# A change to a kernel

A Trainium2 kernel in Tile. Each change is traced through the code before it is run; then its result is given, and at the end why.

## The inputs

From the reference program:

~~~python
D_MODEL = 1024
BATCH = 1
SEQ = 256
DEPTH = 1
HEAD_DIM = 64
BRANCH_W = D_MODEL // 4
N_BRANCH = 4
N_HEADS = BRANCH_W // HEAD_DIM
SC_K = 3
SB_BLOCK = 128
SSM_GROUPS = 2
SSM_STATE = 64
SSM_CONV_K = 4
SSM_CHUNK = 256
SSM_CONV_DIM = BRANCH_W + 2 * SSM_GROUPS * SSM_STATE
MOBA_BLOCK = 256
MOBA_TOPK = 3
MOBA_QCHUNK = 128
SEQ_MULTIPLE = 256
FFN_HIDDEN = ((8 * D_MODEL + 3 * 256 - 1) // (3 * 256)) * 256
RMS_EPS = 1e-6
W_A_IN = 3 * BRANCH_W
W_B_IN = 3 * BRANCH_W
W_C_IN = BRANCH_W + SSM_CONV_DIM + N_HEADS
W_D_IN = 3 * BRANCH_W
W_G_IN = N_BRANCH * D_MODEL
IN_SPLITS = [W_A_IN, W_A_IN + W_B_IN, W_A_IN + W_B_IN + W_C_IN,
             W_A_IN + W_B_IN + W_C_IN + W_D_IN]
N_IN = W_A_IN + W_B_IN + W_C_IN + W_D_IN + W_G_IN
DEPTH_2 = 2
N_MIXERS = 2
RET_HEADS = 4
RET_QK_DIM = D_MODEL // RET_HEADS
RET_V_DIM = 2 * RET_QK_DIM
RET_QK_WIDTH = RET_HEADS * RET_QK_DIM
RET_V_WIDTH = RET_HEADS * RET_V_DIM
RET_IN_WIDTH = 2 * RET_QK_WIDTH + 2 * RET_V_WIDTH
def setup_inputs(seed=0):
    out = dict(first_inputs(seed))
    for name, value in second_inputs(seed + 1).items():
        if name != "x":
            out[name + "_2"] = value
    return out
def setup_inputs(seed=0):
    import zlib
    import numpy as np
    out = dict(_drawn_inputs(seed))
    spreads = {}
    factors = {}
    for name, (base, spread) in spreads.items():
        noise = np.random.default_rng([zlib.crc32(name.encode()), seed]).standard_normal(out[name].shape)
        drawn = base * np.exp(spread * noise) if base else spread * noise
        out[name] = __import__('jax').numpy.asarray(drawn.astype(out[name].dtype))
    for name, factor in factors.items():
        out[name] = (out[name] * factor).astype(out[name].dtype)
    return out
~~~

## The kernel

This version passes the check below. Parts that the changes do not touch are left out, as marked.

~~~python
from contextlib import ExitStack
import numpy as np
import concourse.bass as bass
import concourse.tile as tile
from concourse import mybir
from concourse._compat import with_exitstack
F32 = mybir.dt.float32
F32R = mybir.dt.float32r
I32 = mybir.dt.int32
AF = mybir.ActivationFunctionType
ALU = mybir.AluOpType
AX = mybir.AxisListType
P = 128
D = 1024
S = 256
KD = 8
FF = 2816
NFF = FF // P
E = 8
FE = 3584
NFE = FE // P
UN = 2048
UE = 42
EPS = 1e-6
NEG = -1.0e30
C_N1, C_N2, C_FG, C_MIX0, C_MIX1, C_FFN0, C_FFN1 = (8 * i for i in range(7))
C_SNG = 56
C_CA = 58
C_SCW = 64
C_SCB = 80
C_SD = 84
C_GN = 86
C_DTB = 102
C_ALOG = 106
C_RDL = 110
C_SMALL = 118
NCOL = 118 + 8 * 4 + 8 * 8
O_ID = 0
O_TLT = 128
O_IOTA = 256
O_BEF = 384
O_IO8 = 512
O_MD = 520
O_MS = 904
O_TLE = 1288
O_TGE = 1544
NCST = 1672
H_F2 = 2 * 134 + 1
@with_exitstack
def kernel_body(
    ctx: ExitStack,
    tc: tile.TileContext,
    xT_d: bass.AP,
    ws_d: bass.AP,
    cols_d: bass.AP,
    cst_d: bass.AP,
    rot_d: bass.AP,
    fnorm_d: bass.AP,
    out: bass.AP,
    stop: str = "",
    dbg: dict | None = None,
):
    nc = tc.nc
    NU = ws_d.shape[0]
    WB = 4
    HP = 300
    ZB = 1
    HU = UN // 2
    NRAW, R2N, R3N, R4N = 6, 4, 2, 1
    const = ctx.enter_context(tc.tile_pool(name="const", bufs=1))
    rawp = ctx.enter_context(tc.tile_pool(name="rawp", bufs=NRAW))
    wp = ctx.enter_context(tc.tile_pool(name="wp", bufs=WB))
    psp = ctx.enter_context(tc.tile_pool(name="psp", bufs=2, space=bass.MemoryType.PSUM))
    ctx.enter_context(tc.manual_schedule(engines={mybir.EngineType.PE, mybir.EngineType.SP}))
    def dump(name, ap):
        if dbg and name in dbg:
            nc.gpsimd.dma_start(dbg[name], ap.bitcast(F32) if ap.dtype != F32 else ap)
    raw = []
    wq = []
    nf = [0]
    def fetch(pool):
        if nf[0] < NU:
            t = pool.tile([P, UN], F32, tag="raw", name="raw")
            for h in range(2 if nf[0] == 0 else 1):
                n = HU if nf[0] == 0 else UN
                nc.sync.dma_start(t[:, h * n:(h + 1) * n], ws_d[nf[0]][:, h * n:(h + 1) * n])
                if nf[0] == 0 and h == 0:
                    for k in range(2, KD, 2):
                        nc.sync.dma_start(xT[:, k:k + 2], xT_d[:, k:k + 2])
            raw.append((t, pool))
            nf[0] += 1
    def more_room(name, n):
        pool = ctx.enter_context(tc.tile_pool(name=name, bufs=n))
        for _ in range(n):
            fetch(pool)
    half_ = [0, 0]
    def split(scales=None):
        if not raw or (half_[1] == H_F2 and scales is None):
            return
        half_[1] += 1
        r = raw[0][0][:, half_[0] * HU:(half_[0] + 1) * HU]
        wh = wp.tile([P, HU], F32R, tag="wh", name="wh")
        wl = wp.tile([P, HU], F32R, tag="wl", name="wl")
        if scales is None:
            nc.scalar.activation(out=wh, in_=r, func=AF.Copy)
            nc.vector.tensor_tensor(out=wl, in0=r, in1=wh.bitcast(F32), op=ALU.subtract)
        else:
            for t in range(2):
                o = slice(t * 512, t * 512 + 512)
                nc.scalar.activation(out=wh[:, o], in_=r[:, o], func=AF.Copy, scale=scales[:, t:t + 1])
                nc.vector.scalar_tensor_tensor(out=wl[:, o], in0=r[:, o], scalar=scales[:, t:t + 1],
                                               in1=wh[:, o].bitcast(F32), op0=ALU.mult, op1=ALU.subtract)
        wq.append((wh, wl))
        if half_[0]:
            fetch(raw.pop(0)[1])
        half_[0] ^= 1
    side = []
    def beside(gen, wait=1):
        side.append([wait, gen])
    def advance(item):
        try:
            item[0] = next(item[1]) or 1
        except StopIteration:
            side.remove(item)
    def finish_side():
        while side:
            for item in list(side):
                advance(item)
    def chain(*gens):
        for g in gens:
            yield from g()
    def half(ahead=True):
        for item in list(side):
            item[0] -= 1
            if item[0] <= 0:
                advance(item)
        if ahead:
            split()
        return wq.pop(0)
    def bank(tag="mm", shape=(P, 2, S)):
        return psp.tile(list(shape), F32, tag=tag, name=tag, bufs={"mm": 4, "sd": 2, "dn": 2}[tag])
    mm = nc.tensor.matmul
    def mm3T(ps, u, b, xh, xl, start, stop):
        wh, wl = u
        c = slice(b * P, (b + 1) * P)
        mm(ps, wh[:, c], xh, start=start, stop=False)
        mm(ps, wh[:, c], xl, start=False, stop=False)
        mm(ps, wl[:, c], xh, start=False, stop=stop)
    def unitT(xh, xl):
        ps = bank()
        for cb in range(2):
            u = half()
            for k in range(KD):
                mm3T(ps[:, cb], u, k, xh[:, k], xl[:, k], k == 0, k == KD - 1)
        return ps
    def unit_late(xh, xl, late=2):
        ps = [bank("mm", (P, S)) for _ in range(2)]
        us = []
        for cb in range(2):
            us.append(half())
            for k in range(KD - late):
                mm3T(ps[cb], us[cb], k, xh[:, k], xl[:, k], k == 0, False)
        for cb in range(2):
            for k in range(KD - late, KD):
                mm3T(ps[cb], us[cb], k, xh[:, k], xl[:, k], False, k == KD - 1)
        return ps
    def stripX(xh, xl, mid=None):
        pss = [bank("mm", (P, 512)) for _ in range(2)]
        for h in range(4):
            wh, wl = half()
            for t in range(2):
                ts_ = slice(t * P, (t + 1) * P)
                for kk in range(2):
                    k = 2 * h + kk
                    c = slice(kk * 512, (kk + 1) * 512)
                    mm(pss[t], xh[:, k, ts_], wh[:, c], start=k == 0, stop=False)
                    mm(pss[t], xl[:, k, ts_], wh[:, c], start=False, stop=False)
                    mm(pss[t], xh[:, k, ts_], wl[:, c], start=False, stop=k == KD - 1)
            if h == 1 and mid is not None:
                mid()
        return pss
    def bc2(ap):
        return ap.unsqueeze(1).to_broadcast([P, 2, S])
    xT = const.tile([P, KD, S], F32, name="xT")
    cols = const.tile([P, NCOL], F32, name="cols")
    cst = const.tile([P, O_MD], F32, name="cst")
    sm = ctx.enter_context(tc.tile_pool(name="sm", bufs=2))
    pd1 = ExitStack()
    D1 = pd1.enter_context(tc.tile_pool(name="D1", bufs=1))
    pa = ExitStack()
    A = pa.enter_context(tc.tile_pool(name="A", bufs=1))
    pm = ExitStack()
    M = pm.enter_context(tc.tile_pool(name="M", bufs=1))
    cstA = M.tile([P, NCST - O_MD], F32, name="cstA")
    nc.sync.dma_start(cols, cols_d)
    nc.sync.dma_start(xT[:, 0:2], xT_d[:, 0:2])
    for _ in range(2):
        fetch(rawp)
    nc.sync.dma_start(cst, cst_d[:, 0:O_MD])
    nc.sync.dma_start(cstA, cst_d[:, O_MD:NCST])
    for _ in range(NRAW - 2):
        fetch(rawp)
    ident = cst[:, O_ID:O_ID + P]
    tlt = cst[:, O_TLT:O_TLT + P]
    iota1 = cst[:, O_IOTA:O_IOTA + P]
    io8 = cst[:, O_IO8:O_IO8 + 8]
    before = cst[:, O_BEF:O_BEF + 2 * E * E].rearrange("p (a e f) -> p a e f", a=2, e=E)
    mdiag, mstrict, tle, tge = (cstA[:, o - O_MD:o - O_MD + n] for o, n in
                                ((O_MD, 384), (O_MS, 384), (O_TLE, 256), (O_TGE, P)))
    ones = const.tile([P, P], F32, name="ones")
    nc.vector.memset(ones, 1.0)
    def col(c, n=1):
        return cols[:, c:c + n]
    xh = const.tile([P, KD, S], F32R, name="xh")
    xl = const.tile([P, KD, S], F32R, name="xl")
    ss = const.tile([P, S], F32, name="ss")
    ss2 = D1.tile([P, S], F32, name="ss2")
    rrow2 = D1.tile([P, S], F32, name="rrow2")
    rcol = const.tile([P, 2], F32, name="rcol")
    rcol2 = const.tile([P, 2], F32, name="rcol2")
    gmix = const.tile([P, KD], F32, name="gmix")
    lg = const.tile([P, 8], F32, name="lg")
    def rsqrt(dst, var, n, scale):
        v, a = (sm.tile([P, n], F32, tag=f"rs{i}_{n}", name=f"rs{i}") for i in range(2))
        h = sm.tile([P, n], I32, tag=f"rsh_{n}", name="rsh")
        nc.vector.tensor_scalar(out=v, in0=var, scalar1=scale, scalar2=EPS, op0=ALU.mult, op1=ALU.add)
        nc.vector.tensor_scalar(out=h, in0=v.bitcast(I32), scalar1=1, scalar2=None, op0=ALU.logical_shift_right)
        y = sm.tile([P, n], F32, tag=f"rsy_{n}", name="rsy")
        nc.vector.tensor_scalar(out=y.bitcast(I32), in0=h, scalar1=-1.0, scalar2=float(0x5F3759DF), op0=ALU.mult, op1=ALU.add)
        for i in range(3):
            nc.vector.scalar_tensor_tensor(out=a, in0=y, scalar=-0.5, in1=y, op0=ALU.mult, op1=ALU.mult)
            nc.vector.tensor_tensor(out=a, in0=a, in1=v, op=ALU.mult)
            nc.vector.scalar_tensor_tensor(out=dst if i == 2 else y, in0=a, scalar=1.5, in1=y, op0=ALU.add, op1=ALU.mult)
    def log1p_exp(x, n):
        e, u, l, d, m = (sm.tile([P, n], F32, tag=f"sp{i}_{n}", name=f"sp{i}", bufs=1) for i in range(5))
# ... lines 236 to 238 left out
        nc.scalar.activation(out=l, in_=u, func=AF.Ln)
        nc.vector.tensor_scalar(out=d, in0=u, scalar1=-1.0, scalar2=None, op0=ALU.add)
        nc.vector.tensor_scalar(out=m, in0=d, scalar1=0.0, scalar2=None, op0=ALU.is_equal)
        nc.vector.tensor_tensor(out=d, in0=d, in1=m, op=ALU.add)
        nc.vector.reciprocal(out=d, in_=d)
        nc.vector.tensor_tensor(out=l, in0=l, in1=d, op=ALU.mult)
        nc.vector.tensor_tensor(out=l, in0=l, in1=m, op=ALU.add)
        nc.vector.tensor_tensor(out=l, in0=l, in1=e, op=ALU.mult)
        return l
    def colsum(ssum):
        ps = bank("sd", (P, 2, 2))
        for t in range(2):
            mm(ps[:, t], ssum[:, t * P:(t + 1) * P], ones[:, 0:2], start=True, stop=True)
        return ps[:, :, 0]
    def rms_col(dst, ssum):
        rsqrt(dst, colsum(ssum), 2, 1.0 / D)
    def to_row(srcs):
        ps = bank("sd", (P, len(srcs) * P))
        for i, c in enumerate(srcs):
            dg = sm.tile([P, P], F32, tag="dg", name="dg")
            nc.vector.tensor_scalar(out=dg, in0=ident, scalar1=c, scalar2=None, op0=ALU.mult)
            mm(ps[:, i * P:(i + 1) * P], ones, dg, start=True, stop=True)
        return ps
    def rms_row(dst, c):
        nc.vector.tensor_copy(out=dst, in_=to_row([c[:, 0:1], c[:, 1:2]]))
    def resplit(c, n, gcol, ssum=None, first=False):
        for j in range(c, c + n):
            g = gcol[:, j:j + 1]
            nc.scalar.activation(out=xh[:, j], in_=xT[:, j], func=AF.Copy, scale=g)
            nc.vector.scalar_tensor_tensor(out=xl[:, j], in0=xT[:, j], scalar=g, in1=xh[:, j].bitcast(F32),
                                           op0=ALU.mult, op1=ALU.subtract)
        if ssum is not None:
            sumsq(c, n, ssum, first)
    def sumsq(c, n, ssum, first, scale=None):
        for j in range(c, c + n):
            kw = {} if scale is None else {"scale": scale[:, j:j + 1]}
            if first and j == c:
                nc.scalar.activation(out=ssum, in_=xT[:, j], func=AF.Square, **kw)
            else:
                sq = sm.tile([P, S], F32, tag="sq", name="sq")
                nc.scalar.activation(out=sq, in_=xT[:, j], func=AF.Square, **kw)
                eng = nc.vector if j == KD - 1 else nc.gpsimd
                eng.tensor_tensor(out=ssum, in0=ssum, in1=sq, op=ALU.add)
    resplit(0, 2, col(C_N1, 8))
    split()
    for c in range(2, KD, 2):
        resplit(c, 2, col(C_N1, 8))
    for _ in range(WB - 2):
        split()
    sumsq(0, KD, ss, True)
    with pa:
        rrow = A.tile([P, S], F32, name="rrow")
        y4 = [(A.tile([P, 2, S], F32R, name=f"y{i}h"), A.tile([P, 2, S], F32R, name=f"y{i}l")) for i in range(4)]
        gate = A.tile([P, 4, 4, S], F32, name="gate")
        def evT(ps, name, out_ap=None):
            t = M.tile([P, 2, S], F32, name=name) if out_ap is None else out_ap
            nc.vector.tensor_tensor(out=t, in0=ps, in1=bc2(rrow), op=ALU.mult)
            return t
        def hilo(dst, j, src):
            h, l = dst
            nc.scalar.activation(out=h[:, j], in_=src, func=AF.Copy)
            nc.vector.tensor_tensor(out=l[:, j], in0=src, in1=h[:, j].bitcast(F32), op=ALU.subtract)
        xbc = M.tile([P, 2, 3 + S], F32, name="xbc")
        xc = M.tile([P, 4, S], F32, name="xc")
        cx = M.tile([P, 2, 2 + S], F32, name="cx")
        nc.gpsimd.memset(xbc[:, :, 0:3], 0.0)
        nc.gpsimd.memset(cx[:, :, 0:2], 0.0)
        wdt = M.tile([P, KD, 4], F32, name="wdt")
        nc.gpsimd.tensor_tensor(out=wdt, in0=col(C_SMALL, 32).rearrange("p (k c) -> p k c", c=4),
                                in1=col(C_N1, 8).unsqueeze(2).to_broadcast([P, KD, 4]), op=ALU.mult)
        tnegT = M.tile([P, 256], F32, name="tnegT")
        nc.gpsimd.tensor_scalar(out=tnegT, in0=tle, scalar1=-NEG, scalar2=NEG, op0=ALU.mult, op1=ALU.add)
        dtx = M.tile([P, 16], F32, name="dtx")
        scr = xT.rearrange("p a b -> p (a b)")
        T01 = ((0, slice(0, P)), (1, slice(P, 384)))
        def moba(j, qT, kT, vb):
# ... lines 315 to 320 left out
            p = M.tile([P, 2, 384], F32, tag="t3a", name="mb_p")
            mx = sm.tile([P, 2, 2], F32, tag="mb_m", name="mb_m")
            l = sm.tile([P, 2, 2], F32, tag="mb_l", name="mb_l")
# ... lines 324 to 341 left out
            pT = M.tile([P, 2, 384], F32, tag="t3b", name="mb_pT")
# ... lines 343 to 351 left out
        def av(j, w, vb, vo, dst):
            ps = bank("sd", (P, S))
            for e in range(2):
                o = slice(64 * e, 64 * e + 64)
                vc = slice(vo + j * P + 64 * e, vo + j * P + 64 * e + 64)
                mm(ps[o, 0:S], vb[:, 0, vc], w[:, e, 0:S], start=True, stop=False)
                mm(ps[o, P:S], vb[:, 1, vc], w[:, e, S:384], start=False, stop=True)
            hilo(dst, j, ps)
        def stick(j, qT, kT, vb):
            z = M.tile([P, 2, 384], F32, tag="t3a", name="sb_z")
            a = M.tile([P, 2, 384], F32, tag="t3b", name="sb_a")
# ... lines 363 to 384 left out
        def dt_proj():
            ps = bank("dn", (P, 2, 4))
            for t in range(2):
                for k in range(KD):
                    mm(ps[:, t], xT[:, k, t * P:(t + 1) * P], wdt[:, k], start=k == 0, stop=k == KD - 1)
            for t in range(2):
                nc.vector.scalar_tensor_tensor(out=dtx[:, 4 * t:4 * t + 4], in0=ps[:, t], scalar=rcol[:, t:t + 1],
                                               in1=col(C_DTB, 4), op0=ALU.mult, op1=ALU.add)
            nc.vector.tensor_copy(out=dtx[:, 8:16], in_=col(C_RDL, 8))
        def tap(dst, src, w):
            t = M.tile([P, S], F32, tag="tap", name="tap", bufs=2)
            nc.scalar.activation(out=t, in_=src, func=AF.Copy, scale=col(w))
            nc.gpsimd.tensor_tensor(out=dst, in0=dst, in1=t, op=ALU.add)
        def conv_s(b0):
            for b in (b0, b0 + 1):
                w = C_SCW + 4 * b
                nc.scalar.activation(out=xc[:, b], in_=xbc[:, b - b0, 3:3 + S], func=AF.Identity, scale=col(w + 3),
                                     bias=col(C_SCB + b))
                for i in range(3):
                    tap(xc[:, b], xbc[:, b - b0, i:i + S], w + i)
        def ssd(zT):
            lp = log1p_exp(dtx, 16)
            dt = M.tile([P, 2, 4], F32, name="dt")
            adt = M.tile([P, 2, 4], F32, name="adt")
            ea = sm.tile([P, 4], F32, tag="ea", name="ea", bufs=1)
# ... lines 410 to 416 left out
            adb = M.tile([P, 4, 2, P], F32, tag="s4", name="adb")
# ... lines 418 to 421 left out
            acs = M.tile([P, 2, 4], F32, name="acs")
# ... lines 423 to 470 left out
            s4 = M.tile([P, 4, S], F32, tag="s4", name="s4")
            yg, sq = s4[:, 0:2], s4[:, 2:4]
            for g in range(2):
                nc.vector.scalar_tensor_tensor(out=yg[:, g], in0=xc[:, g], scalar=col(C_SD + g), in1=ps[:, g],
                                               op0=ALU.mult, op1=ALU.add)
            nc.vector.tensor_tensor(out=yg, in0=yg, in1=zT, op=ALU.mult)
            nc.scalar.activation(out=sq, in_=yg, func=AF.Square)
            yield 2
            ps = bank("dn", (P, 4, 2))
            for g in range(2):
                for t in range(2):
                    mm(ps[:, 2 * g + t], sq[:, g, t * P:(t + 1) * P], ones[:, 0:2], start=True, stop=True)
            rg = sm.tile([P, 4], F32, tag="rg", name="rg", bufs=1)
            rsqrt(rg, ps[:, :, 0], 4, 1.0 / P)
# ... lines 485 to 491 left out
        def conva(bg):
            cv = M.tile([P, 2, S], F32, tag="xa", name="cv")
            for j in range(2):
                w = C_CA + 3 * j
                nc.gpsimd.tensor_scalar(out=cv[:, j], in0=cx[:, j, 2:2 + S], scalar1=col(w + 2), scalar2=None, op0=ALU.mult)
                for i in range(2):
                    tap(cv[:, j], cx[:, j, i:i + S], w + i)
            nc.gpsimd.tensor_tensor(out=cv, in0=cv, in1=bg, op=ALU.mult)
            for j in range(2):
                hilo(y4[0], j, cv[:, j])
# ... lines 502 to 507 left out
        vbd = M.tile([P, 2, 512], F32, name="vbd")
# ... lines 509 to 531 left out
        for i, n in enumerate(("ya", "yb", "yc", "yd")):
            dump(n, y4[i][0])
        pm.close()
        if stop == "A":
            return
        nc.sync.dma_start(xT, xT_d)
        B = pa.enter_context(tc.tile_pool(name="B", bufs=2))
        mh = B.tile([P, KD, S], F32R, name="mh", bufs=1)
        ml = B.tile([P, KD, S], F32R, name="ml", bufs=1)
        def branch(c, gt):
            u = half()
            tt = []
            for ip in range(2):
# ... lines 545 to 549 left out
                t = B.tile([P, 2, S], F32, tag=f"bt{ip}", name=f"bt{ip}")
                nc.vector.tensor_tensor(out=t, in0=ps, in1=gt[:, 2 * ip:2 * ip + 2], op=ALU.mult)
                tt.append(t)
            eng = nc.vector if c == KD - 1 else nc.gpsimd
            eng.tensor_tensor(out=tt[0], in0=tt[0], in1=tt[1], op=ALU.add)
            eng.tensor_tensor(out=tt[1][:, 0], in0=tt[0][:, 0], in1=tt[0][:, 1], op=ALU.add)
# ... lines 556 to 559 left out
        for c in range(4, KD, 2):
            gg = []
            for _ in range(2):
                g = B.tile([P, 4, S], F32, tag="gate2", name="gate2")
                for h in range(2):
                    ps = unitT(xh, xl)
                    nc.vector.tensor_tensor(out=g[:, 2 * h:2 * h + 2], in0=ps, in1=bc2(rrow), op=ALU.mult)
                    nc.scalar.activation(out=g[:, 2 * h:2 * h + 2], in_=g[:, 2 * h:2 * h + 2], func=AF.Sigmoid)
                gg.append(g)
            for i in range(2):
                branch(c + i, gg[i])
        for cc in range(4):
            c = 2 * cc
            if cc:
                pj = unitT(mh, ml)
                pj = [pj[:, 0], pj[:, 1]]
            else:
                pj = unit_late(mh, ml)
            for j in range(2):
                nc.vector.tensor_tensor(out=xT[:, c + j], in0=xT[:, c + j], in1=pj[j], op=ALU.add)
            resplit(c, 2, col(C_N2, 8), ss, c == 0)
        dump("x1", xT)
    if stop == "B":
        pd1.close()
        return
    def ffn(after):
        with ExitStack() as pf:
            H = pf.enter_context(tc.tile_pool(name="H", bufs=1))
            T = pf.enter_context(tc.tile_pool(name="T", bufs=2))
            rrow = H.tile([P, S], F32, name="rrow")
            hh = H.tile([P, NFF, S], F32R, name="hh")
            hl = H.tile([P, NFF, S], F32R, name="hl")
            def act(j, ps):
                t = T.tile([P, 2, S], F32, tag="t", name="t")
                nc.vector.tensor_tensor(out=t, in0=ps, in1=bc2(rrow), op=ALU.mult)
                s = T.tile([P, S], F32, tag="s", name="s")
                nc.scalar.activation(out=s, in_=t[:, 0], func=AF.Silu)
                eng = nc.vector if j == NFF - 1 else nc.gpsimd
                eng.tensor_tensor(out=s, in0=s, in1=t[:, 1], op=ALU.mult)
                nc.scalar.activation(out=hh[:, j], in_=s, func=AF.Copy)
                nc.vector.tensor_tensor(out=hl[:, j], in0=s, in1=hh[:, j].bitcast(F32), op=ALU.subtract)
            ps0 = unitT(xh, xl)
            rms_col(rcol, ss)
            ps1 = unitT(xh, xl)
            rms_row(rrow, rcol)
            act(0, ps0)
            act(1, ps1)
            for j in range(2, NFF):
                act(j, unitT(xh, xl))
            b = 0
            for c in range(KD):
                ps = bank("mm", (P, S))
                for j in range(NFF):
                    if b % 8 == 0:
                        u = half()
                    mm3T(ps, u, b % 8, hh[:, j], hl[:, j], j == 0, j == NFF - 1)
                    b += 1
                nc.vector.tensor_tensor(out=xT[:, c], in0=xT[:, c], in1=ps, op=ALU.add)
                after(c)
    nc.vector.tensor_tensor(out=gmix, in0=col(C_FG, 8), in1=col(C_MIX0, 8), op=ALU.mult)
    def after1(c):
        resplit(c, 1, gmix, ss, c == 0)
        sumsq(c, 1, ss2, c == 0, scale=col(C_FG, 8))
    ffn(after1)
    dump("x2", xT)
    if stop == "C":
        pd1.close()
        return
    with ExitStack() as pr:
        R = pr.enter_context(tc.tile_pool(name="R", bufs=1))
        R2 = pr.enter_context(tc.tile_pool(name="R2", bufs=2))
        rot = R.tile([P, 2, S], F32, name="rot")
        dtab = R2.tile([P, 2, 2, S], F32, tag="gs", name="dtab", bufs=1)
        nc.sync.dma_start(rot, rot_d[:, 0:2 * S].rearrange("p (a b) -> p a b", a=2))
        nc.sync.dma_start(dtab, rot_d[:, 2 * S:6 * S].rearrange("p (a b c) -> p a b c", a=2, b=2))
        yh = R.tile([P, 16, S], F32R, name="yh")
        yl = R.tile([P, 16, S], F32R, name="yl")
        dec = R.tile([P, 4, 2, S], F32, name="dec")
        sT = {}
        yn_t = {}
        def rowscale_cols():
            rms_col(rcol, ss)
            v = sm.tile([P, 2], F32, tag="rs_q2", name="rs_q2", bufs=1)
            nc.vector.tensor_tensor(out=v, in0=rcol, in1=rcol, op=ALU.mult)
            nc.vector.tensor_tensor(out=v, in0=v, in1=colsum(ss2), op=ALU.mult)
            rsqrt(rcol2, v, 2, 1.0 / D)
            nc.vector.tensor_tensor(out=rcol2, in0=rcol2, in1=rcol, op=ALU.mult)
        def rotate(ps, tag):
            a = R2.tile([P, 2, S], F32, tag="ra", name="ra", bufs=1)
            b = R2.tile([P, 2, S], F32, tag="rb", name="rb", bufs=1)
            o = R2.tile([P, 2, S], F32, tag=tag, name=tag)
            nc.vector.tensor_tensor(out=a, in0=ps, in1=bc2(rot[:, 0]), op=ALU.mult)
            nc.vector.tensor_tensor(out=b, in0=ps, in1=bc2(rot[:, 1]), op=ALU.mult)
            nc.gpsimd.tensor_tensor(out=o[:, 0], in0=a[:, 0], in1=b[:, 1], op=ALU.subtract)
            nc.gpsimd.tensor_tensor(out=o[:, 1], in0=b[:, 0], in1=a[:, 1], op=ALU.add)
            return o
        def scores(h, q, k):
            ps = bank("sd", (P, 2, S))
            for m in range(2):
                for x in range(2):
                    mm(ps[:, m], k[:, x, m * P:(m + 1) * P], q[:, x], start=x == 0, stop=x == 1)
            sT[h] = R2.tile([P, 2, S], F32, tag="sT", name="sT")
            nc.vector.scalar_tensor_tensor(out=sT[h].rearrange("p a b -> p (a b)"), in0=ps.rearrange("p a b -> p (a b)"),
                                           scalar=0.0625, in1=dec[:, h].rearrange("p a b -> p (a b)"),
                                           op0=ALU.mult, op1=ALU.mult)
            yield 1
        def ret_av(h, v):
            for t in range(2):
# ... lines 668 to 670 left out
                st = sm.tile([P, 6], F32, tag="bn", name="bn")
                mv = sm.tile([P, 2], F32, tag="mv", name="mv")
                r = sm.tile([P, 1], F32, tag="bnr", name="bnr")
# ... lines 674 to 676 left out
                yn = R2.tile([P, 512], F32, tag=f"yn{t}", name="yn")
# ... lines 678 to 694 left out
        def scores_av(h, q, k, v):
            yield from scores(h, q, k)
            yield from ret_av(h, v)
        def rows0():
            rms_row(rrow2, rcol2)
            nc.vector.tensor_tensor(out=rot, in0=rot, in1=bc2(rrow2), op=ALU.mult)
        for h in range(4):
            pq = unitT(xh, xl)
            if h == 0:
                rowscale_cols()
            else:
                q = rotate(pq, "q")
            pk = unitT(xh, xl)
            if h:
                k = rotate(pk, "k")
                beside(scores(h, q, k), 3)
            vps = stripX(xh, xl, mid=rows0 if h == 0 else None)
            if h == 0:
                q = rotate(pq, "q")
# ... lines 714 to 719 left out
            v = R2.tile([P, 2, 512], F32, tag="v", name="v", bufs=1)
            for t in range(2):
                nc.scalar.activation(out=v[:, t], in_=vps[t], func=AF.Copy, scale=rcol2[:, t:t + 1])
            if h:
                beside(ret_av(h, v), 2)
            else:
                beside(scores_av(h, q, k, v), 2)
            gps = stripX(xh, xl)
            gs = R2.tile([P, 2, 512], F32, tag="gs", name="gs", bufs=1)
            for t in range(2):
                nc.scalar.activation(out=gs[:, t], in_=gps[t], func=AF.Silu, scale=rcol2[:, t:t + 1])
                nc.vector.tensor_tensor(out=yn_t[h, t], in0=yn_t[h, t], in1=gs[:, t], op=ALU.mult)
            beside(ret_y(h), 2)
            if h == 1:
                rms_row(rrow2, rcol)
                for c in range(KD):
                    nc.vector.scalar_tensor_tensor(out=xT[:, c], in0=xT[:, c], scalar=col(C_FG + c), in1=rrow2,
                                                   op0=ALU.mult, op1=ALU.mult)
                dump("h0", xT)
        for c in range(KD):
            ps = bank("mm", (P, S))
            for j in range(16):
                if j % 8 == 0:
                    u = half()
                mm3T(ps, u, j % 8, yh[:, j], yl[:, j], j == 0, j == 15)
            nc.vector.tensor_tensor(out=xT[:, c], in0=xT[:, c], in1=ps, op=ALU.add)
            resplit(c, 1, col(C_FFN0, 8), ss, c == 0)
        dump("h1", xT)
    if stop == "D":
        pd1.close()
        return
    pd1.close()
    more_room("raw2p", R2N)
    ffn(lambda c: resplit(c, 1, col(C_MIX1, 8), ss, c == 0))
    dump("h2", xT)
    if stop == "E":
        return
    Q = ctx.enter_context(tc.tile_pool(name="Q", bufs=1))
    acc = Q.tile([P, 2, D], F32, name="acc")
    identr = Q.tile([P, P], F32R, name="identr")
    nc.gpsimd.tensor_copy(out=identr, in_=ident)
    wrg = Q.tile([P, KD, E], F32, name="wrg")
    nc.gpsimd.tensor_tensor(out=wrg, in0=col(C_SMALL + 32, 64).rearrange("p (k c) -> p k c", c=E),
                            in1=col(C_FFN1, 8).unsqueeze(2).to_broadcast([P, KD, E]), op=ALU.mult)
    th = xh.rearrange("p (t a) s -> p t (a s)", t=2)
    tl = xl.rearrange("p (t a) s -> p t (a s)", t=2)
    if R3N:
        more_room("raw3p", R3N)
    with ExitStack() as pn:
        N = pn.enter_context(tc.tile_pool(name="N", bufs=1))
        zh = N.tile([P, KD, S], F32R, name="zh")
        zl = N.tile([P, KD, S], F32R, name="zl")
        f1h, f1l = half()
        fg = {}
        FW = 258
        def along_d(g):
            f = fg[g] = [N.tile([P, 2, FW], F32R, tag=f"f{n}", name=f"f{n}", bufs=3) for n in "hl"]
# ... lines 777 to 787 left out
        def prod(dst, f, o, cs):
            for t in range(2):
                c = slice(t * 512 + cs * S, t * 512 + cs * S + S)
                mm(dst, f[0][:, t, o], f2h[:, c], start=t == 0, stop=False)
                mm(dst, f[1][:, t, o], f2h[:, c], start=False, stop=False)
                mm(dst, f[0][:, t, o], f2l[:, c], start=False, stop=t == 1)
        def along_s(g):
# ... lines 795 to 797 left out
            sn = N.tile([P, S], F32, tag="sn", name="sn", bufs=2)
            z = N.tile([P, 2, S], F32, tag="z", name="z", bufs=ZB)
# ... lines 800 to 820 left out
        for g in range(4):
            along_s(g)
        xg, xT_ = {}, [xT[:, j] for j in range(KD)]
        lps2 = [bank("sd", (P, E)) for _ in range(2)]
        def to_tok(src, c, tag):
            ps = bank(tag, (P, 2, S))
            for t in range(2):
                for b in range(2):
                    nc.tensor.transpose(ps[:, t, b * P:(b + 1) * P], src[c + b][:, t * P:(t + 1) * P], ident)
            return ps, slice(c * P, c * P + S)
        def logits(c):
            for t in range(2):
                for k in (c, c + 1):
                    mm(lps2[t], xT[:, k, t * P:(t + 1) * P], wrg[:, k], start=k == 0, stop=k == KD - 1)
        def tokens(c):
            ps, o = to_tok(xg, c, "dn")
            nc.scalar.activation(out=th[:, :, o], in_=ps, func=AF.Copy)
            nc.vector.tensor_tensor(out=tl[:, :, o], in0=ps, in1=th[:, :, o].bitcast(F32), op=ALU.subtract)
        def tok_gen(c):
            logits(c)
            tokens(c)
            yield 1
        for cc in range(4):
            ps = unit_late(zh, zl) if cc == 0 else unitT(zh, zl)
            c = 2 * cc
            for j in range(2):
                nc.vector.tensor_tensor(out=xT[:, c + j], in0=xT[:, c + j], in1=ps[:, j] if cc else ps[j], op=ALU.add)
            for j in (c, c + 1):
                xg[j] = N.tile([P, S], F32, tag="xg", name="xg", bufs=3)
                nc.scalar.activation(out=xg[j], in_=xT[:, j], func=AF.Copy, scale=col(C_FFN1 + j))
            sumsq(c, 2, ss, c == 0)
            if cc < 2:
                beside(tok_gen(c), 2)
        dump("h3", xT)
        if stop == "F":
            finish_side()
# ... lines 857 to 860 left out
        pos = Q.tile([P, 2, E], F32, name="pos")
        L = Q.tile([P, 2, E], F32, name="L")
        cnt = Q.tile([P, 2, E], F32, name="cnt")
        both = Q.tile([P, 2, E], F32, name="both")
        dif = N.tile([P, 2, E, E], F32, tag="sn", name="dif", bufs=2)
        cmpt = N.tile([P, 2, E, 2, E], F32, tag="z", name="cmpt", bufs=ZB)
# ... lines 867 to 891 left out
    gts = Q.tile([P, 2, E], F32, name="gts")
    ovi = Q.tile([P, 2], I32, name="ovi")
    def weights_of_tokens():
        sel = [Q.tile([P, 2, E], F32, name=f"sel{i}") for i in range(2)]
        w12 = [Q.tile([P, 2], F32, name=f"w{i}") for i in range(2)]
        tmp = Q.tile([P, 2, E], F32, name="tmp8")
        for i in range(2):
            nc.vector.tensor_scalar(out=sel[i], in0=cnt, scalar1=float(i), scalar2=None, op0=ALU.is_equal)
            nc.vector.tensor_tensor(out=tmp, in0=sel[i], in1=L, op=ALU.mult)
            nc.vector.tensor_reduce(out=w12[i], in_=tmp, axis=AX.X, op=ALU.add)
        nc.vector.tensor_tensor(out=w12[1], in0=w12[1], in1=w12[0], op=ALU.subtract)
        nc.vector.tensor_tensor(out=w12[1], in0=w12[1], in1=rcol, op=ALU.mult)
        nc.scalar.activation(out=w12[1], in_=w12[1], func=AF.Exp)
        nc.vector.tensor_scalar(out=w12[0], in0=w12[1], scalar1=1.0, scalar2=None, op0=ALU.add)
        nc.vector.reciprocal(out=w12[0], in_=w12[0])
        nc.vector.tensor_tensor(out=w12[1], in0=w12[1], in1=w12[0], op=ALU.mult)
        for i in range(2):
            nc.vector.tensor_tensor(out=sel[i], in0=sel[i], in1=w12[i].unsqueeze(2).to_broadcast([P, 2, E]), op=ALU.mult)
        nc.vector.tensor_tensor(out=gts, in0=sel[0], in1=sel[1], op=ALU.add)
        ovf = Q.tile([P, 2], F32, name="ovf")
        nc.vector.tensor_scalar(out=tmp, in0=pos, scalar1=float(P), scalar2=None, op0=ALU.is_gt)
        nc.vector.tensor_reduce(out=ovf, in_=tmp, axis=AX.X, op=ALU.add)
        ps = bank("sd", (P, 2))
        mm(ps, ones, ovf, start=True, stop=True)
        nc.vector.tensor_copy(out=ovi, in_=ps)
    if R4N:
        more_room("raw4p", R4N)
    with ExitStack() as pe:
        G = pe.enter_context(tc.tile_pool(name="G", bufs=1))
        G2 = pe.enter_context(tc.tile_pool(name="G2", bufs=2))
        def gather(posc):
            so = G2.tile([P, 2, P], F32R, tag="so", name="so")
            for t in range(2):
                nc.vector.tensor_scalar(out=so[:, t], in0=iota1, scalar1=posc(t), scalar2=None, op0=ALU.is_equal)
            ex = G.tile([P, 2, KD, P], F32R, tag="ex", name="ex")
            sot = G2.tile([P, 2, P], F32R, tag="sot", name="sot")
            rs = G2.tile([P, 1], F32, tag="rsl", name="rsl")
            def tokens_of(hf):
                ps = bank("sd", (P, 4, P))
                for b in range(4):
                    c = slice((4 * hf + b) * P, (4 * hf + b + 1) * P)
                    for i, (src, t) in enumerate(((th, 0), (th, 1), (tl, 0), (tl, 1))):
                        mm(ps[:, b], src[:, t, c], so[:, t], start=i == 0, stop=i == 3)
                ks = slice(4 * hf, 4 * hf + 4)
                nc.scalar.activation(out=ex[:, 0, ks], in_=ps, func=AF.Copy)
                nc.vector.tensor_tensor(out=ex[:, 1, ks], in0=ps, in1=ex[:, 0, ks].bitcast(F32), op=ALU.subtract)
            def rest():
                ps = bank("sd", (P, 2 * P + 2))
                for t in range(2):
                    mm(ps[:, t * P:(t + 1) * P], so[:, t], identr, start=True, stop=True)
                for t in range(2):
                    mm(ps[:, 2 * P:2 * P + 1], so[:, t].bitcast(F32), rcol[:, t:t + 1], start=t == 0, stop=t == 1)
                nc.vector.tensor_copy(out=rs, in_=ps[:, 2 * P:2 * P + 1])
                nc.vector.tensor_copy(out=sot.rearrange("p a b -> p (a b)"), in_=ps[:, 0:2 * P])
            return ex, sot, rs, [lambda: tokens_of(0), lambda: tokens_of(1), rest]
        def experts(ex, rs, half_fn, hooks=None):
            eh, el = ex[:, 0], ex[:, 1]
            pd = [bank("dn", (P, 512)) for _ in range(2)]
            n = [0]
            sg, hq, ht = {}, {}, {}
            def nexth():
                if hooks and n[0] in hooks:
                    hooks[n[0]]()
                n[0] += 1
                return half_fn()
            def strip(mid=None):
                ps = bank("mm", (P, 512))
                for h in range(4):
                    if h == 2 and mid is not None:
                        mid()
                    wh, wl = nexth()
                    for kk in range(2):
                        k = 2 * h + kk
                        c = slice(kk * 512, (kk + 1) * 512)
                        mm(ps, eh[:, k], wh[:, c], start=k == 0, stop=False)
                        mm(ps, el[:, k], wh[:, c], start=False, stop=False)
                        mm(ps, eh[:, k], wl[:, c], start=False, stop=k == KD - 1)
                return ps
            def gate_strip(s, mid=None):
                ps = strip(mid)
                sg[s] = G2.tile([P, 512], F32, tag="sg", name="sg")
                nc.scalar.activation(out=sg[s], in_=ps, func=AF.Silu, scale=rs)
            def up_strip(s):
                ps = strip()
                hq[s] = G2.tile([P, 512], F32, tag="h", name="h")
                nc.vector.scalar_tensor_tensor(out=hq[s], in0=ps, scalar=rs, in1=sg[s], op0=ALU.mult, op1=ALU.mult)
            def turn(s):
                ps = bank("sd", (P, 4, P))
                for b in range(4):
                    nc.tensor.transpose(ps[:, b], hq[s][:, b * P:(b + 1) * P], ident)
                hh = G2.tile([P, 4, P], F32R, tag="hth", name="hth")
                hl = G2.tile([P, 4, P], F32R, tag="htl", name="htl")
                nc.scalar.activation(out=hh, in_=ps, func=AF.Copy)
                nc.vector.tensor_tensor(out=hl, in0=ps, in1=hh.bitcast(F32), op=ALU.subtract)
                ht[s] = (hh, hl)
            def down(s, mid=None):
                hh, hl = ht[s]
                for b in range(4):
                    if b == 2 and mid is not None:
                        mid()
                    wh, wl = nexth()
                    first, last_ = s == 0 and b == 0, s == 6 and b == 3
                    for hf in range(2):
                        c = slice(hf * 512, hf * 512 + 512)
                        mm(pd[hf], hh[:, b], wh[:, c], start=first, stop=False)
                        mm(pd[hf], hl[:, b], wh[:, c], start=False, stop=False)
                        mm(pd[hf], hh[:, b], wl[:, c], start=False, stop=last_)
            gate_strip(0)
            up_strip(0)
            for s in range(1, 7):
                gate_strip(s, lambda: turn(s - 1))
                up_strip(s)
                down(s - 1, (lambda: turn(6)) if s == 6 else None)
            down(6)
            return pd
        def result(pd):
            r = []
            for hf in range(2):
                yh = G2.tile([P, 512], F32R, tag="hth", name="yh")
                yl = G2.tile([P, 512], F32R, tag="htl", name="yl")
                nc.scalar.activation(out=yh, in_=pd[hf], func=AF.Copy)
                nc.vector.tensor_tensor(out=yl, in0=pd[hf], in1=yh.bitcast(F32), op=ALU.subtract)
                r.append((yh, yl))
            return r
        def combine(res, sot, gcol, hfs=range(2)):
            for hf in hfs:
                yh, yl = res[hf]
                for t in range(2):
                    ps = bank("sd", (P, 512))
                    mm(ps, sot[:, t], yh, start=True, stop=False)
                    mm(ps, sot[:, t], yl, start=False, stop=True)
                    o = slice(hf * 512, hf * 512 + 512)
                    nc.vector.scalar_tensor_tensor(out=acc[:, t, o], in0=ps, scalar=gcol(t), in1=acc[:, t, o],
                                                   op0=ALU.mult, op1=ALU.add)
        def gath(e):
            return gather(lambda t: pos[:, t, e:e + 1])
        fn = xT.rearrange("p a b -> p (a b)")[:, 0:D]
        nxt = gath(0)
        nxt[3][0]()
        nxt[3][1]()
        finish_rms()
        last = None
        for e in range(E):
            ex, sot, rs, _ = nxt
            if last:
                hooks = {4: lambda a=last: combine(*a, (0,)), 8: lambda a=last: combine(*a, (1,))}
            else:
                hooks = {1: nxt[3][2], 4: weights_of_tokens}
            if e + 1 < E:
                nxt = gath(e + 1)
                hooks.update(zip((77, 79, 81), nxt[3]))
            pd = experts(ex, rs, half, hooks)
            last = (result(pd), sot, lambda t, e=e: gts[:, t, e:e + 1])
            if e == 0:
                nc.sync.dma_start(fn, fnorm_d)
                n_over = [nc.values_load(ovi[0:1, t:t + 1], min_val=0, max_val=2 * S) for t in range(2)]
                dump("gts", gts)
                dump("pos", pos)
        combine(*last)
        with tc.tile_pool(name="O", bufs=1) as O:
            ecur = O.tile([P, E], F32, name="ecur")
            emask = O.tile([P, E], F32, name="emask")
            epos = O.tile([P, 2], F32, name="epos")
            egts = O.tile([P, 2], F32, name="egts")
            etmp = O.tile([P, 2, E], F32, name="etmp")
            with tc.If(n_over[0] + n_over[1] > 0):
                nc.vector.tensor_copy(out=ecur, in_=io8)
                with tc.For_i(0, E, 1) as ev:
                    nc.vector.tensor_scalar(out=emask, in0=ecur, scalar1=-8.0, scalar2=None, op0=ALU.is_equal)
                    for src, dst in ((pos, epos), (gts, egts)):
                        nc.vector.tensor_tensor(out=etmp, in0=src, in1=emask.unsqueeze(1).to_broadcast([P, 2, E]), op=ALU.mult)
                        nc.vector.tensor_reduce(out=dst, in_=etmp, axis=AX.X, op=ALU.add)
                    nc.vector.tensor_scalar(out=epos, in0=epos, scalar1=float(-P), scalar2=None, op0=ALU.add)
                    cnt_ = [0]
                    cur_ = []
                    def ohalf():
                        i, h = divmod(cnt_[0], 2)
                        if h == 0:
                            t = rawp.tile([P, UN], F32, tag="raw", name="oraw")
                            nc.sync.dma_start(t, ws_d[bass.ds(ev * UE + (NU - E * UE + i), 1)].rearrange("a p n -> p (a n)"))
                            cur_[:] = [t]
                        r = cur_[0][:, h * HU:(h + 1) * HU]
                        wh = wp.tile([P, HU], F32R, tag="wh", name="owh")
                        wl = wp.tile([P, HU], F32R, tag="wl", name="owl")
                        nc.scalar.activation(out=wh, in_=r, func=AF.Copy)
                        nc.vector.tensor_tensor(out=wl, in0=r, in1=wh.bitcast(F32), op=ALU.subtract)
                        cnt_[0] += 1
                        return wh, wl
                    oex, osot, ors, steps = gather(lambda t: epos[:, t:t + 1])
                    for f in steps:
                        f()
                    combine(result(experts(oex, ors, ohalf)), osot, lambda t: egts[:, t:t + 1])
                    nc.vector.tensor_scalar(out=ecur, in0=ecur, scalar1=-1.0, scalar2=None, op0=ALU.add)
        v4 = Q.tile([P, 2, 2], F32, name="v4")
        v = Q.tile([P, 2], F32, name="fv")
        r = Q.tile([P, 2], F32, name="fr")
        for hf in range(2):
            o = slice(hf * 512, hf * 512 + 512)
            for t in range(2):
                sq = G2.tile([P, 512], F32, tag="h", name="sqf")
                nc.vector.scalar_tensor_tensor(out=sq, in0=acc[:, t, o], scalar=1.0, in1=acc[:, t, o], op0=ALU.mult,
                                               op1=ALU.mult, accum_out=v4[:, t, hf:hf + 1])
                nc.gpsimd.tensor_tensor(out=acc[:, t, o], in0=acc[:, t, o], in1=fn[:, o], op=ALU.mult)
        nc.vector.tensor_tensor(out=v, in0=v4[:, :, 0], in1=v4[:, :, 1], op=ALU.add)
        rsqrt(r, v, 2, 1.0 / D)
        for hf in range(2):
            o = slice(hf * 512, hf * 512 + 512)
            for t in range(2):
                if t:
                    nc.scalar.activation(out=acc[:, t, o], in_=acc[:, t, o], func=AF.Copy, scale=r[:, t:t + 1])
                else:
                    nc.vector.tensor_scalar(out=acc[:, t, o], in0=acc[:, t, o], scalar1=r[:, t:t + 1], scalar2=None, op0=ALU.mult)
                nc.sync.dma_start(out[t * P:(t + 1) * P, o], acc[:, t, o])
def _T2(blocks):
    a = np.stack(blocks)
    n = a.shape[0] // 16
    return np.ascontiguousarray(a.reshape(n, 16, P, P).transpose(0, 2, 1, 3)).reshape(n, P, UN)
def _wT(W, cbs):
    return _T2([W[k * P:(k + 1) * P, c:c + P] for c in cbs for k in range(W.shape[0] // P)])
def _wX(W, c0s):
    o = []
    for c in c0s:
        a = W[:, c:c + 512].reshape(-1, 4, P, 512)
        o.append(np.ascontiguousarray(a.transpose(0, 2, 1, 3)).reshape(-1, P, UN))
    return np.concatenate(o)
def _fourier():
    i = np.arange(256)
    ang = 2.0 * np.pi * ((i[:, None] * i[None, :]) % 256) / 256.0
    c, s = np.cos(ang), np.sin(ang)
    u = np.zeros((P, UN), np.float64)
    for k in range(2):
        r = slice(k * P, (k + 1) * P)
# ... lines 1124 to 1129 left out
def pack(inputs):
# ... lines 1131 to 1141 left out
    def gates(cs):
        parts.append(_wT(w, [og + i * D + c * P for c in cs for i in range(4)]))
    def branches(cs):
        parts.append(_T2([wb[i, k * P:(k + 1) * P, c * P:(c + 1) * P] for c in cs for i in range(4) for k in range(2)]))
# ... lines 1146 to 1158 left out
    parts.append(_wT(f["ret_w_out_2"][0], range(0, D, P)))
    dg, du = f["dense_w_gate_2"][0], f["dense_w_up_2"][0]
    parts.append(_T2([m[k * P:(k + 1) * P, j * P:(j + 1) * P] for j in range(NFF) for m in (dg, du) for k in range(KD)]))
    parts.append(_wT(f["dense_w_down_2"][0], range(0, D, P)))
    parts.append(_fourier())
# ... lines 1164 to 1166 left out
    for e in range(E):
        g, u = f["moe_w_gate_2"][0, e], f["moe_w_up_2"][0, e]
        dn = np.ascontiguousarray(f["moe_w_down_2"][0, e].reshape(14, 2, P, D).transpose(0, 2, 1, 3)).reshape(14, P, UN)
        for s in range(7):
            parts.append(_wX(g, [512 * s]))
# ... lines 1172 to 1177 left out
    def put(c, v):
        a = np.asarray(v).reshape(-1, P).T
        cols[:, c:c + a.shape[1]] = a
# ... lines 1181 to 1222 left out
    for m in range(2):
        d = n[None, :] - (m * P + i)[:, None]
        rot[:, (2 + m) * S:(3 + m) * S] = np.maximum(d, 0)
        rot[:, (4 + m) * S:(5 + m) * S] = np.maximum(-d, 0)
    xT = np.ascontiguousarray(f["x"][0].T.reshape(KD, P, S).transpose(1, 0, 2))
    fnorm = np.ascontiguousarray(np.broadcast_to(f["final_norm_2"], (P, D)))
    return {"xT": xT, "ws": ws, "cols": cols, "cst": cst, "rot": rot, "fnorm": fnorm}
def kernel(**inputs):
    import concourse.bacc as _bacc
# ... lines 1232 to 1235 left out
    for name, a in pack(inputs).items():
        arrays[f"in_{name}_dram"] = a
        args.append(nc.dram_tensor(f"in_{name}_dram", a.shape, mybir.dt.from_np(a.dtype), kind="ExternalInput").ap())
    args.append(nc.dram_tensor("out_0_dram", (S, D), F32, kind="ExternalOutput").ap())
# ... lines 1240 to 1244 left out
~~~

## The check

Each version is built for the chip and then run in the instruction-level simulator with its race detector on. The run must end, and the outputs must be finite and agree with the reference within bounds. A version can fail by a data race, a semaphore race, a deadlock, NaN or inf, wrong values, a read of memory that it has not written, or a refusal by the build. The simulator fills memory that was never written with NaN and refuses most reads of bytes that still belong to an earlier tile. Tile gives a tile its slot at its first write; tiles of one tag take their slots in the order in which the code first writes them, while other ready work may be reordered; a deadlock over slots is found when the kernel is built.

## Change 1, to the kernel above

~~~diff
--- before.py
+++ after.py
@@ -66,7 +66,7 @@
     HP = 300
     ZB = 1
     HU = UN // 2
-    NRAW, R2N, R3N, R4N = 6, 4, 2, 1
+    NRAW, R2N, R3N, R4N = 6, 4, 2, 2
     const = ctx.enter_context(tc.tile_pool(name="const", bufs=1))
     rawp = ctx.enter_context(tc.tile_pool(name="rawp", bufs=NRAW))
     wp = ctx.enter_context(tc.tile_pool(name="wp", bufs=WB))
@@ -80,9 +80,10 @@
     nf = [0]
     def fetch(pool):
         if nf[0] < NU:
-            t = pool.tile([P, UN], F32, tag="raw", name="raw")
-            for h in range(2 if nf[0] == 0 else 1):
-                n = HU if nf[0] == 0 else UN
+            t = pool if isinstance(pool, bass.AP) else pool.tile([P, UN], F32, tag="raw", name="raw")
+            ends = nf[0] in (0, NU - 1)
+            for h in range(2 if ends else 1):
+                n = HU if ends else UN
                 nc.sync.dma_start(t[:, h * n:(h + 1) * n], ws_d[nf[0]][:, h * n:(h + 1) * n])
                 if nf[0] == 0 and h == 0:
                     for k in range(2, KD, 2):
@@ -185,6 +186,8 @@
     cols = const.tile([P, NCOL], F32, name="cols")
     cst = const.tile([P, O_MD], F32, name="cst")
     sm = ctx.enter_context(tc.tile_pool(name="sm", bufs=2))
+    pt = ExitStack()
+    TMP = pt.enter_context(tc.tile_pool(name="TMP", bufs=2, side="right"))
     pd1 = ExitStack()
     D1 = pd1.enter_context(tc.tile_pool(name="D1", bufs=1))
     pa = ExitStack()
@@ -255,7 +258,7 @@
     def to_row(srcs):
         ps = bank("sd", (P, len(srcs) * P))
         for i, c in enumerate(srcs):
-            dg = sm.tile([P, P], F32, tag="dg", name="dg")
+            dg = TMP.tile([P, P], F32, tag="dg", name="dg")
             nc.vector.tensor_scalar(out=dg, in0=ident, scalar1=c, scalar2=None, op0=ALU.mult)
             mm(ps[:, i * P:(i + 1) * P], ones, dg, start=True, stop=True)
         return ps
@@ -275,7 +278,7 @@
             if first and j == c:
                 nc.scalar.activation(out=ssum, in_=xT[:, j], func=AF.Square, **kw)
             else:
-                sq = sm.tile([P, S], F32, tag="sq", name="sq")
+                sq = TMP.tile([P, S], F32, tag="sq", name="sq")
                 nc.scalar.activation(out=sq, in_=xT[:, j], func=AF.Square, **kw)
                 eng = nc.vector if j == KD - 1 else nc.gpsimd
                 eng.tensor_tensor(out=ssum, in0=ssum, in1=sq, op=ALU.add)
@@ -581,6 +584,7 @@
         dump("x1", xT)
     if stop == "B":
         pd1.close()
+        pt.close()
         return
     def ffn(after):
         with ExitStack() as pf:
@@ -624,6 +628,7 @@
     dump("x2", xT)
     if stop == "C":
         pd1.close()
+        pt.close()
         return
     with ExitStack() as pr:
         R = pr.enter_context(tc.tile_pool(name="R", bufs=1))
@@ -747,6 +752,7 @@
         dump("h1", xT)
     if stop == "D":
         pd1.close()
+        pt.close()
         return
     pd1.close()
     more_room("raw2p", R2N)
@@ -914,8 +920,10 @@
         ps = bank("sd", (P, 2))
         mm(ps, ones, ovf, start=True, stop=True)
         nc.vector.tensor_copy(out=ovi, in_=ps)
+    pt.close()
     if R4N:
         more_room("raw4p", R4N)
+    fetch(xT.rearrange("p a b -> p (a b)"))
     with ExitStack() as pe:
         G = pe.enter_context(tc.tile_pool(name="G", bufs=1))
         G2 = pe.enter_context(tc.tile_pool(name="G2", bufs=2))
@@ -969,11 +977,11 @@
                 return ps
             def gate_strip(s, mid=None):
                 ps = strip(mid)
-                sg[s] = G2.tile([P, 512], F32, tag="sg", name="sg")
+                sg[s] = G2.tile([P, 512], F32, tag="sg", name="sg", bufs=1)
                 nc.scalar.activation(out=sg[s], in_=ps, func=AF.Silu, scale=rs)
             def up_strip(s):
                 ps = strip()
-                hq[s] = G2.tile([P, 512], F32, tag="h", name="h")
+                hq[s] = G2.tile([P, 512], F32, tag="h", name="h", bufs=1)
                 nc.vector.scalar_tensor_tensor(out=hq[s], in0=ps, scalar=rs, in1=sg[s], op0=ALU.mult, op1=ALU.mult)
             def turn(s):
                 ps = bank("sd", (P, 4, P))
@@ -1025,7 +1033,6 @@
                                                    op0=ALU.mult, op1=ALU.add)
         def gath(e):
             return gather(lambda t: pos[:, t, e:e + 1])
-        fn = xT.rearrange("p a b -> p (a b)")[:, 0:D]
         nxt = gath(0)
         nxt[3][0]()
         nxt[3][1]()
@@ -1043,10 +1050,11 @@
             pd = experts(ex, rs, half, hooks)
             last = (result(pd), sot, lambda t, e=e: gts[:, t, e:e + 1])
             if e == 0:
-                nc.sync.dma_start(fn, fnorm_d)
                 n_over = [nc.values_load(ovi[0:1, t:t + 1], min_val=0, max_val=2 * S) for t in range(2)]
                 dump("gts", gts)
                 dump("pos", pos)
+        fn = rawp.tile([P, UN], F32, tag="raw", name="fn")[:, 0:D]
+        nc.sync.dma_start(fn, fnorm_d)
         combine(*last)
         with tc.tile_pool(name="O", bufs=1) as O:
             ecur = O.tile([P, E], F32, name="ecur")
@@ -1088,7 +1096,7 @@
         for hf in range(2):
             o = slice(hf * 512, hf * 512 + 512)
             for t in range(2):
-                sq = G2.tile([P, 512], F32, tag="h", name="sqf")
+                sq = G2.tile([P, 512], F32, tag="h", name="sqf", bufs=1)
                 nc.vector.scalar_tensor_tensor(out=sq, in0=acc[:, t, o], scalar=1.0, in1=acc[:, t, o], op0=ALU.mult,
                                                op1=ALU.mult, accum_out=v4[:, t, hf:hf + 1])
                 nc.gpsimd.tensor_tensor(out=acc[:, t, o], in0=acc[:, t, o], in1=fn[:, o], op=ALU.mult)
~~~

### Trace

**Step 1. The hunks, in order.**
- `R4N` 1 → 2: pool raw4p holds two 8192-byte slots per partition.
- `fetch`: accepts a `bass.AP` as a fixed buffer; unit `NU - 1` is also loaded in two halves.
- New pool TMP (bufs 2, right side) under its own stack `pt`.
- `dg` in `to_row` and `sq` in `sumsq` move from sm to TMP.
- `pt.close()` on the stops B, C and D.
- `pt.close()` after `weights_of_tokens` is defined, then raw4p, then `fetch(xT.rearrange(...))`.
- Tags `sg` and `h` (and `sqf`) get `bufs=1`.
- `fn` leaves xT for a tile of rawp's tag "raw"; its load moves from the end of e == 0 to after the expert loop.

**Step 2. Does `fetch` move the right bytes?** For the first unit `ends` is true, n = 1024, and the xT loads still follow h = 0 because of `nf[0] == 0 and h == 0`. For a middle unit there is one transfer with n = 2048. For NU - 1 there are two transfers, columns 0:1024 and 1024:2048, and the inner condition is false. `split` reads exactly one such half through `half_[0] * HU`, so every byte read is written. The xT view has 8·256 = 2048 fp32 columns, equal to UN. It slices like a tile. `raw.append((t, pool))` stores the view as its own pool, so `fetch(raw.pop(0)[1])` loads it again after its second half is split. This closes if the rearranged view is a `bass.AP`; the kernel already treats such views as access patterns.

**Step 3. Is the weight order kept?** `raw` is a list used first in, first out, and `nf[0]` rises with each append. At the new point the list gets two raw4p units, then the xT unit. `split` takes `raw[0]` in that order. `H_F2` counts splits, not buffers, so the Fourier gate is unaffected.

**Step 4. Is xT still needed when the fetch overwrites it?** Printed readers are the residual adds, the `xg` activations, `sumsq(c, 2, ss, ...)` and `logits`. All are in the N block, traced before the fetch, and Tile orders the DMA after them. `xT_` suggests transposes of xT into `acc`; those lines, and the body of `finish_rms`, are left out (among 857 to 891). A generator still pending in `side` that reads xT would read weights. The printed hooks name only `rest`, `weights_of_tokens`, `combine` and the gathers, and none reads xT. The old `fn` overwrite came only at the end of e == 0, so it gives no help here. This remains a residual risk, not a finding.

**Step 5. Can the SP queue block for ever on that DMA?** SP order is manual: raw4p loads, the xT load, then the refills. The xT load waits for the N-block readers. Those need only weight units loaded earlier on SP, since `half()` pops units already split. Each refill waits for ACT and DVE to read the popped unit, exactly as a pool slot would. No wait points forward.

**Step 6. Does one `sg` slot suffice?** s = 0: `sg[0]` is written, then `up_strip(0)` reads it. s = 1: `gate_strip(1)` writes `sg[1]` after that read. s = 6 is the same, and the next expert starts after `up_strip(6)`. At any time one is live.

**Step 7. Does one `h` slot suffice?** `hq[0]` is written in `up_strip(0)`. `gate_strip(1, lambda: turn(s - 1))` transposes it at h == 2, before `up_strip(1)` writes `hq[1]`. The middle trip s = 3 reads `hq[2]` before writing `hq[3]`. At s = 6, `turn(6)` runs inside `down(5)`, and nothing writes the tag before the next expert. The lambda runs within its own trip, so `s` is right. PE waits only backwards. `sqf` takes the slot four times after the last turn, each released after its DVE write.

**Step 8. Are TMP tiles used after `pt.close()`?** `dg` comes only through `to_row`, called by `rms_row`; the printed calls are in `ffn` and the retention part, all earlier. `sumsq` is last called in the `cc` loop of N. `finish_rms` is hidden; the expert code uses `rcol` as a column (`rcol[:, t:t + 1]`), for which `rms_col` is enough and that uses only sm. Closing order does not conflict with the left pools, because TMP sits alone on the right.

**Step 9. Does it fit?** Peak bytes per partition with G, G2 and O open:
- const: 24576 + 864 + 2080 + 512 + 1024 + 128 = 29184.
- rawp 49152, wp 32768, raw2p 32768, raw3p 16384, raw4p 16384.
- Q as printed: about 9696.
- G: 8192. G2: so 2048, sot 2048, rsl 64, sg 2048, h 2048, hth 4096, htl 4096 = 16448. O: 192.
- sm as printed, with 32-byte padding: about 1048, or 1304 if the hidden `ret_av` takes an `rsqrt` of width 1.

The sum is about 212472. The Trainium skill's SBUF page gives about 208 KiB usable, 212992 bytes. That leaves about 520 bytes, less any hidden sm or Q tiles. The change adds 8192 and takes away 3072 (TMP) and 4096 (sg, h), a net 1024. It fits on the printed lines, narrowly. Earlier phases only move 3072 bytes from sm to TMP.

**Step 10. Who writes `fn` and is its slot safe?** After the loop all units are split, so the six rawp slots become free. `nc.sync.dma_start(fn, fnorm_d)` writes all 1024 columns, read by GpSimd in the final loop; Tile places the wait. `fn` stays live across the `For_i`, where `ohalf` takes 42 "raw" tiles per trip. Must the seventh tile have `fn`'s slot? Slots are taken from a free pool at first write, so five circulate; each `oraw` is released after its two splits. A strict rotation would deadlock, but allocation from a free pool closes this.

**Step 11. Removed load at e == 0.** Nothing reads `fn` before the final loop, so no wait is lost. `values_load` of `ovi` stays put, with `weights_of_tokens` at hook 4 of e = 0 before it.

**Step 12. Operand legality.** The new destinations are SBUF fp32; no PSUM bank or engine assignment changes. DMA from SP into SBUF is plain, without cast.

**Step 13. Weighing.** No fault follows from the printed lines. The riskiest new access is the weight DMA into xT, closed by the last xT readers in the N block being traced before `fetch(xT.rearrange(...))`. The remaining doubts are a hidden late read of xT, the few hundred bytes of space, and `fn` held in rawp over the loop. The forecast is a pass.

Verdict before the run: it passes the check (chance of passing: 77 in 100).

### Result

The version deadlocked.

~~~text
DeadlockException: Deadlock detected!
Tile oraw_18882 (needed by I-18798, BassTileConditionalBlock from kernel.py::1065) is waiting for a slot of tag 'raw' of pool 'rawp' (bufs=6); only 1 of that tag's slots is held (by fn_18772), but this control-flow block can't start until as many are free as its body uses.
If the tiles on a line above must be live at the same time, raise bufs= for their tag or give some of them another tag.
  line 1248, in kernel: with _tile.TileContext(nc) as tc:
~~~

## Trying a fix

The message names `oraw`, written first by `ohalf` inside the `tc.If` block. One `experts` call takes 7 · 12 = 84 halves, so 42 `oraw` tiles pass through tag "raw" of rawp, whose bufs is 6. The block cannot start until all 6 slots are free, but 1 is held by `fn`: it is loaded before the block and read by GpSimd only after it, so no release can come first. Five circulating slots do not satisfy that start condition. The change's line `fn = rawp.tile(...)` set this off. The repair can give `fn` 4096 bytes outside every tag the body uses. A new tile would exceed the roughly 520 bytes that step 9 leaves; xT is already allocated, and after the expert loop its weight units have all been split.

~~~diff
--- before.py
+++ after.py
@@ -1054,5 +1054,5 @@
                 dump("gts", gts)
                 dump("pos", pos)
-        fn = rawp.tile([P, UN], F32, tag="raw", name="fn")[:, 0:D]
+        fn = xT.rearrange("p a b -> p (a b)")[:, 0:D]
         nc.sync.dma_start(fn, fnorm_d)
         combine(*last)
~~~

`fn` then holds no pool slot, so all six rawp slots can be free when the block starts. Its DMA stays after the expert loop, behind the last splits that read xT in program order, and neither the block nor the final norm writes xT again. The extra weight buffers remain and no space is added. What remains is the narrow SBUF total, or a left-out late reader of xT, that the deadlock may have hidden; a pass is more likely. Chance of passing: 87 in 100.

The patched version passed the check.

The pass confirms that with `fn` in xT the overflow block can start, and that the build found room; it leaves the byte total unproven, and the patched version was not run on a chip. The patch cures the fault for the check. It gives up only the move of `fn` out of xT. The cause takes step 9's "roughly 520 bytes"; recounted, the printed lines leave less, still too few for `fn`.

## Why change 1 failed

The deciding rule, as the message puts it, is that this control-flow block can't start until as many slots of the tag are free as its body uses. It comes from the scheduling of everything inside a `tc.If` as one discrete unit, and the message states it. Before the change `fn` was a view of xT, in the pool const, so no tile of tag "raw" was live over the block.

On a chip. The build stops while the instructions are being ordered, so no program exists and nothing reaches a chip.

The trace in hindsight. Step 10 went wrong. It raised the right question, with `fn` live across the `For_i` and 42 tiles per trip, then closed it with "five circulate" and "allocation from a free pool closes this". It weighed only strict rotation and one tile at a time from a free pool, and assumed that `oraw` tiles could claim slots singly once the block was running.

The printed code showed that `ohalf` allocates from `rawp` with tag "raw" under `tc.If`, and that the readers of `fn` come after that block. What was missing was the demand for slots at the block's entry. Step 13 then said that no fault follows from the printed lines, which is false, and forecast a pass although it listed `fn` held in rawp as a doubt.

The entries of step 9 add up to 212472 with the larger sm figure, but that figure is too low. The printed sm tags, padded to 32 bytes a slot, take 1248 bytes, or 1504 with an `rsqrt` of width 1, so the sum is 212672 and less than step 9's figure is left. The conclusion that it fits holds, since the patched version opens the same pools and passed.

To carry over. When a change gives a tile a tag that is also allocated inside a `tc.If` or `For_i` block, check whether that tile is first written before the block, not used in it, and last used after it. If so, count the tag's slots left free at entry against those that the body uses, here all six, since this block does not start with fewer.
